# A change to a kernel

A Trainium2 kernel in raw Bass. Each change is traced through the code before it is run; then its result is given, and at the end why.

## The inputs

From the reference program:

~~~python
D_MODEL = 1024
BATCH = 1
SEQ = 1024
DEPTH = 2
CTX_LEN = 256
GRID_W = 64
D_BRANCH = D_MODEL // 2
N_EVEN = (DEPTH + 1) // 2
N_ODD = DEPTH // 2
POOL_WINDOWS = (2, 4, 8, 16)
POOL_GROUP = D_BRANCH // len(POOL_WINDOWS)
SHORT_CONV_W = 3
RWKV_HEAD = 64
RWKV_HEADS = D_BRANCH // RWKV_HEAD
D_DECAY_LORA = 32
D_AAA_LORA = 32
D_GATE_LORA = 96
CONF_CONV_W = 31
EVEN_IN = 6 * D_BRANCH
ODD_IN = 8 * D_BRANCH
NORM_EPS = 1e-6
LNX_EPS = 64e-5
CONF_LN_EPS = 1e-5
_first_inputs = first_inputs
_narrow_inputs = first_inputs
DEPTH_2 = 1
N_ATT_HEADS = 8
ATT_HEAD_DIM = 64
ATT_WIDTH = N_ATT_HEADS * ATT_HEAD_DIM
KV_LATENT = 128
IDX_HEADS = 4
IDX_DIM = 64
TOPK_MAX = 256
Q_BLOCK = 128
N_MLP_GROUPS = 8
MLP_GROUP_DIM = 64
MLP_WIDTH = N_MLP_GROUPS * MLP_GROUP_DIM
CHUNK = 128
MIX_WIDTH = ATT_WIDTH + MLP_WIDTH
D_FF = 2816
DEEPNORM_ALPHA = float((2 * DEPTH_2) ** 0.25)
DEEPNORM_BETA = float((8 * DEPTH_2) ** -0.25)
LN_EPS = 1e-5
_first_inputs_2 = second_inputs
def setup_inputs(seed=0):
    out = dict(first_inputs(seed))
    for name, value in second_inputs(seed + 1).items():
        if name != "x":
            out[name + "_2"] = value
    return out
def setup_inputs(seed=0):
    import zlib
    import numpy as np
    out = dict(_drawn_inputs(seed))
    spreads = {}
    factors = {'kv_norm_g_2': 2.745}
    for name, (base, spread) in spreads.items():
        noise = np.random.default_rng([zlib.crc32(name.encode()), seed]).standard_normal(out[name].shape)
        drawn = base * np.exp(spread * noise) if base else spread * noise
        out[name] = __import__('jax').numpy.asarray(drawn.astype(out[name].dtype))
    for name, factor in factors.items():
        out[name] = (out[name] * factor).astype(out[name].dtype)
    return out
~~~

## The kernel

This version passes the check below. Parts that the changes do not touch are left out, as marked.

~~~python
from contextlib import ExitStack, contextmanager
import itertools
import concourse.bass as bass
import numpy as np
from concourse import mybir
P = 128
D = 1024
KD = D // P
SEQ = 1024
CTX = 256
T = SEQ + CTX
DB = 512
JB = DB // P
LINE = 64
PAD_T = SEQ + 2 + CTX
# ... lines 16 to 22 left out
MAIN_CHUNKS = [(0, 512), (512, 512)]
# ... lines 24 to 27 left out
HALF = 64
# ... lines 29 to 42 left out
        self.base = 0
# ... lines 44 to 63 left out
def program(nc, A):
# ... lines 65 to 80 left out
    with root:
        def sb(ctx, name, shape):
            return ctx.enter_context(nc.sbuf_tensor(name, shape, fp32))
        def sem(name):
            return Sem(nc, root, name)
        def two_views(ctx, name, shape, dtypes=(fp32, fp32r)):
            at = -(-nc.sbuf_base // 32) * 32
            first = ctx.enter_context(nc.sbuf_tensor(name, shape, dtypes[0]))
            return first, nc.alloc_sbuf_tensor_at(name + "_again", shape, dtypes[1], offset=at)
        PS = root.enter_context(nc.psum_tensor("PS", [P, 8 * 512], fp32))
        def bank(b, n=512, at=0):
            return PS[:, b * 512 + at:b * 512 + at + n]
# ... lines 93 to 100 left out
        def v(name, j=0, n=1):
            return vec[:, VCOL[name] + j:VCOL[name] + j + n]
        dve_step, act_step, pool_step = sem("dve_step"), sem("act_step"), sem("pool_step")
# ... lines 104 to 113 left out
        landed = [sem(f"landed{s}") for s in range(4)]
        slot_in = [sem(f"slot_in{s}") for s in range(2)]
# ... lines 116 to 123 left out
            def _(pool):
                for q in credited:
                    pool.sem_inc(q.h, 1)
                    q.base += 1
                for e, i in EPS.items():
                    nc.gpsimd.memset(epsc[:, i:i + 1], e).then_inc(pool_step.h, 1)
                nc.gpsimd.memset(avg[:, :], 1.0 / D).then_inc(pool_step.h, 1)
        pool_step.base += 5
        STAT_BANKS = (6, 7, 2)
        squared, summed, totalled = sem("squared"), sem("summed"), sem("totalled")
# ... lines 134 to 183 left out
        sq_done, sum_done, std_done, norm_done, mean_done, cen_done = [
            sem(n) for n in ("sq_done", "sum_done", "std_done", "norm_done", "mean_done", "cen_done")]
        def eps_col(e):
            return epsc[:, EPS[e]:EPS[e] + 1]
        class Parts:
            def __init__(self, ctx, name, kt, width):
                self.high = ctx.enter_context(nc.sbuf_tensor(f"{name}_high", [P, kt, width], fp32r))
                self.low = ctx.enter_context(nc.sbuf_tensor(f"{name}_low", [P, kt, width], fp32r))
        def high_part(out, x):
            return nc.scalar.activation(out, x, ACT.Copy)
        def low_part(out, x, high):
            return nc.vector.tensor_tensor(out, x, high.bitcast(fp32), ALU.subtract)
        class Weights:
            def __init__(self, ctx, name, kt):
                self.raw, self.raw_rest = two_views(ctx, f"{name}_raw", [P, 2, kt, P])
                self.high = ctx.enter_context(nc.sbuf_tensor(f"{name}_wh", [P, 2, kt, P], fp32r))
# ... lines 200 to 236 left out
        rstd_ready, scaled, var_summed = sem("rstd_ready"), sem("scaled"), sem("var_summed")
# ... lines 238 to 495 left out
                    def _(sp):
                        for i, (gi, m) in enumerate(items):
                            if i >= 2 or not primed:
                                ring.load(sp, i // 2, i % 2, w_dram[m])
                            if i == 1:
                                head.on_sp(sp)
                        load_following(ring, sp, n_items, following)
                    @block.scalar
                    def _(act):
                        def finish(i):
                            gi, m = items[i]
                            if squares:
                                act.wait_ge(evacuated[i % 2].h, evacuated[i % 2].base + i // 2 + 1)
                                totals.square(act, gi, m)
                        steps = in_turn(n_items, lambda i: ring.cut_high(act, i // 2, i % 2), finish, primed, following)
                        head.lead_act(act)
                        next(steps)
                        head.on_act(act, [0])
                        for i, _ in enumerate(steps):
                            if i == 1:
                                head.on_act(act, range(1, len(chunks)))
                            norm.early_act(act, i, totalled.base)
# ... lines 518 to 572 left out
        def deepnorm_update(m, t, w, at, alpha=ALPHA):
            x = xT[:, m, t:t + w]
            return nc.vector.scalar_tensor_tensor(x, x, alpha, PS[:, at:at + w], ALU.mult, ALU.add)
        def in_e_stage(ring, parts, head, following):
# ... lines 577 to 579 left out
            PW = (SEQ // LINE) * LW + CTX + 16
# ... lines 581 to 639 left out
                    def _(pool):
                        nc.gpsimd.memset(pad[:, :], 0.0).then_inc(pool_step.h, 1)
# ... lines 642 to 822 left out
        conv_done, conf_done, y_ready = sem("conv_done"), sem("conf_done"), sem("y_ready")
        def mix_stage(u_first):
# ... lines 825 to 830 left out
            with ExitStack() as ctx:
# ... lines 832 to 846 left out
                heads_in = sb(ctx, "heads_in", [P, JB, COPIES])
                heads_out = sb(ctx, "heads_out", [COPIES, JB, P])
# ... lines 849 to 879 left out
                M = {n: sem("mx_" + n).h for n in names}
# ... lines 881 to 1153 left out
        def scan_stage():
            NC = P // HALF
# ... lines 1156 to 1168 left out
            with ExitStack() as ctx:
                tin = sb(ctx, "scan_tin", [P, 12, JB, P])
                AR = sb(ctx, "AR", [P, 2, 2, JB, NC, 2, HALF])
# ... lines 1172 to 1215 left out
                with nc.Block("scan") as block:
# ... lines 1217 to 1253 left out
                    def _(dve):
                        link = Link(dve, dve_step)
                        r, k_, vv, kk, ld, aa = range(6)
                        def decays(g, p, ds):
                            if g == 0:
                                dve.wait_ge(reset_in.h, reset_in.base + 16)
                                dve.wait_ge(pool_step.h, pool_step.base + 1)
# ... lines 1261 to 1290 left out
                        def operands(g, p):
                            if g:
                                dve.wait_ge(scan_in_sem.h, g * LOADS + scan_in_sem.base)
                            else:
                                dve.wait_ge(pool_step.h, pool_step.base + 4)
# ... lines 1296 to 1328 left out
                        def body(g, p, out):
# ... lines 1330 to 1340 left out
                            def pairs_turned(c, b):
                                src = PS[:, b * 512:(b + 2) * 512].rearrange("p (u t) -> p u t", t=HALF)
# ... lines 1343 to 1408 left out
                    def _(act):
# ... lines 1410 to 1425 left out
                        def identities():
                            act.wait_ge(loaded.h, loaded.base + 16)
                            act.wait_ge(pool_step.h, pool_step.base + 2)
# ... lines 1429 to 1439 left out
                        def body(g, p, out):
                            last = g == LAST
                            exps = [iter(()) if last else exponentials(g + 1, 1 - p, d) for d in range(2)]
                            def move(dst, src, done, n, ready):
                                act.wait_ge(S[done], n)
                                nc.scalar.activation(dst, src, ACT.Copy).then_inc(S[ready], 1)
# ... lines 1446 to 1494 left out
                    def _(pool):
                        def join_values(g):
                            if g:
                                pool.wait_ge(scan_in_sem.h, g * LOADS + scan_in_sem.base)
                            else:
                                pool.wait_ge(rkv_in.h, rkv_in.base + 32)
                            for d in range(2):
                                for c in range(NC):
                                    nc.gpsimd.tensor_copy(Vc[:, :, c, d], tin[:, 6 * d + 2, :, tokens(c, d)])\
                                        .then_inc(S["v_ready"], 1)
                        for n, x in enumerate((plog[:, :, :, :, :, :], LMB[:, :, :, :], LMK[:, :, :, :], ST[:, :, :, :])):
                            nc.gpsimd.memset(x, 0.0).then_inc(pool_step.h, 1)
                        join_values(0)
                        def body(g, p, out):
                            if g != LAST:
                                join_values(g + 1)
                        all_turns(body)
                    @block.tensor
                    def _(pe):
                        def turn_over(g, p, lo, hi):
# ... lines 1515 to 1518 left out
                            for n in range(lo, hi):
# ... lines 1520 to 1522 left out
                                for j in range(JB):
                                    src = (Vc[:, j], AR[:, p, 0, j], Bc[:, j], Kc[:, j])[m][:, c]
# ... lines 1525 to 1528 left out
                        def body(g, p, out):
# ... lines 1530 to 1545 left out
                            def spread(place, src, lhsT, rhs_, done):
                                for j, h, d in units:
                                    u, at = unit_at(j, h), halves[src(h, d)]
                                    b, n, to = place(h, d)
                                    ins = nc.tensor.matmul(bank(b, HALF, (n + j) * HALF)[halves[to]], lhsT[at, u],
                                                           rhs_[at, u], start=True, stop=True)
                                    if j == JB - 1:
                                        ins.then_inc(S[done], 1)
# ... lines 1554 to 1606 left out
                            def across(b, lhsT, rhs_, done, inc, start=True, stop=True, begin=False, at=0):
                                for j, h, d in units:
                                    hp = halves[h]
                                    ins = nc.tensor.matmul(bank(b + d, HALF, at + j * HALF)[hp], lhsT(j, h, d), rhs_(j, h, d),
                                                           start=start if not begin else j == 0, stop=stop,
                                                           skip_group_check=True)
                                    if inc and j == JB - 1:
                                        ins.then_inc(S[done], 1)
                            for c in range(NC):
                                end = last_turn and c == NC - 1
# ... lines 1617 to 1630 left out
                                if out is not None:
# ... lines 1632 to 1635 left out
                                    for j, h, d in units:
                                        hp = halves[h]
                                        ins = nc.tensor.matmul(bank(o_bank + d, HALF, c * 256 + j * HALF)[hp], ST[hp, d, j],
                                                               AR[hp, p, 1, j, c, d], start=j == 0,
                                                               stop=False, skip_group_check=True)
# ... lines 1641 to 1647 left out
                                if not end:
# ... lines 1649 to 1652 left out
                                if not end:
# ... lines 1654 to 1669 left out
                q.base += 16 * (LAST + 1)
            akk_in.base += 64
            rkv_in.base += 32
            slot_in[0].base += LOADS * LAST
            pool_step.base += 4
            stored[0].base += 32 * MAIN_TURNS
            o_ready.base += 4 * MAIN_TURNS
# ... lines 1677 to 1695 stand in the diff
                    def _(sp):
                        for j in range(JB):
                            for n in (OF, OB):
# ... lines 1699 to 1710 stand in the diff
                        def centred(j):
                            pe.wait_ge(rows_added.h, rows_added.base + j + 2)
                            if j >= 2:
                                pe.wait_ge(rows_kept.h, rows_kept.base + 2 * j - 2)
                            for c, (t, w) in enumerate(MAIN_CHUNKS):
                                last = nc.tensor.matmul(bank(2 * (j % 2) + c), centre[:, :], tin[:, j, OF, t:t + w], start=True,
                                                        stop=True)
# ... lines 1718 to 1743 stand in the diff
                        for j in range(JB):
                            dve.wait_ge(row_in[j].h, row_in[j].base + 32)
                            nc.vector.tensor_tensor(tin[:, j, OF], tin[:, j, OF], tin[:, j, OB], ALU.add)\
# ... lines 1747 to 1765 stand in the diff
                        for j in range(JB):
                            act.wait_ge(rows_centred.h, rows_centred.base + j + 1)
                            rows = PS[:, j % 2 * 1024:j % 2 * 1024 + SEQ]
                            if j >= 2:
                                act.wait_ge(heads_summed.h, heads_summed.base + j - 1)
                            nc.scalar.activation(sq[:, j % 2], rows, ACT.Square).then_inc(rows_kept.h, 1)
                            nc.scalar.activation(o[:, j], rows, ACT.Copy, scale=v("lnx_g", j)).then_inc(rows_kept.h, 1)
# ... lines 1773 to 1795 stand in the diff
            tiles += [(at + j, "shift", j) for at in (4, 8, 12) for j in range(JB)]
            tiles += [(j, "plain", j) for j in range(JB)]
            return tiles + [(ZC_AT + j, "silu", j) for j in range(JB)] + [(ZD_AT + j, "out", j) for j in range(JB)]
        def in_o_stage(ring, parts, head, u_first):
            HALF_TAPS = 15
            TAPS = 2 * HALF_TAPS + 1
            TAPS_A_TILE = 6
            tiles = in_o_order()
# ... lines 1804 to 1809 left out
            def chunks_of(m):
                return ALL_CHUNKS if tiles[m][0] < 12 else MAIN_CHUNKS
# ... lines 1812 to 1817 left out
            with ExitStack() as ctx:
# ... lines 1819 to 1824 left out
                def psum(m):
                    return PS[:, m % 2 * 1536:m % 2 * 1536 + span(m)]
                with nc.Block("in_o") as block:
                    @block.sync
                    def _(sp):
                        for m in range(2, n_tiles):
                            ring.load(sp, m // 2, m % 2, A["in_o"][tiles[m][0]])
                        for m, (tile, kind, j) in enumerate(tiles):
                            if kind == "plain" and j < U_AHEAD:
                                sp.wait_ge(stored[m % 2].h, stored[m % 2].base + 16 * (stores_ahead(m) + 1))
                                sp.dma_start(u_first[:, j], u_pad[j]).then_inc(landed[j].h, 16)
                    @block.gpsimd
                    def _(pool):
                        nc.gpsimd.memset(zpad[:, :, 0:1], 0.0)
                        nc.gpsimd.memset(zpad[:, :, SEQ + 1:SEQ + 3], 0.0)
                        nc.gpsimd.memset(zpad[:, :, PAD_T + 1:PAD_T + 2], 0.0).then_inc(pool_step.h, 1)
# ... lines 1841 to 1875 left out
                    def _(act):
                        def finish(m):
# ... lines 1878 to 1889 left out
                            if m == 2 * JB:
                                act.wait_ge(evacuated[1].h, evacuated[1].base + JB)
                                act.wait_ge(pool_step.h, pool_step.base + 1)
# ... lines 1893 to 1900 left out
                            if kind == "out":
                                act.wait_ge(y_ready.h, y_ready.base + j + 1)
# ... lines 1903 to 1905 left out
                            if kind == "shift":
                                mu = SHIFTED[tile // JB][1]
                                nc.scalar.activation(zmix[:, s], zpad[:, s, 1:PAD_T + 1], ACT.Copy,
                                                     scale=mu_rest[:, mu * 4 + j:mu * 4 + j + 1]).then_inc(rested.h, 1)
# ... lines 1910 to 1921 left out
                        for m, _ in enumerate(steps):
                            if m == MEAN_AFTER:
                                for c, (t, w) in enumerate(MAIN_CHUNKS):
                                    for j in range(JB):
                                        act.wait_ge(cen_done.h, cen_done.base + c * JB + j + 1)
                                        nc.scalar.activation(h[:, j, t:t + w], cv[:, j, t:t + w], ACT.Square)\
                                            .then_inc(sq_done.h, 1)
                            if m == VAR_AFTER:
                                for c in range(2):
                                    act.wait_ge(sum_done.h, sum_done.base + c + 1)
                                    nc.scalar.activation(cstd[:, c], bank(VAR_BANKS[c]), ACT.Sqrt, scale=float(D) / DB,
                                                         bias=eps_col(1e-5)).then_inc(std_done.h, 1)
# ... lines 1934 to 1943 left out
                    def _(dve):
# ... lines 1945 to 1972 left out
                        def finish(m):
# ... lines 1974 to 1983 left out
                            elif kind == "out":
# ... lines 1985 to 1988 left out
                                nc.vector.tensor_tensor(x, x, cv[:, j, :], ALU.mult).then_inc(y_ready.h, 1)
# ... lines 1990 to 1994 left out
                        for m, _ in enumerate(steps):
# ... lines 1996 to 2001 left out
                            if m == MEAN_AFTER:
                                assert taken == TAPS * JB
                                dve.wait_ge(conv_done.h, conv_done.base + TAPS * JB)
                                for c, (t, w) in enumerate(MAIN_CHUNKS):
                                    dve.wait_ge(mean_done.h, mean_done.base + c + 1)
                                    for j in range(JB):
                                        x = cv[:, j, t:t + w]
                                        nc.vector.scalar_tensor_tensor(x, bank(MEAN_BANKS[c]), -float(D) / DB, x,
                                                                       ALU.mult, ALU.add).then_inc(cen_done.h, 1)
                            if m == VAR_AFTER:
                                for c, (t, w) in enumerate(MAIN_CHUNKS):
                                    dve.wait_ge(std_done.h, std_done.base + c + 1)
                                    nc.vector.reciprocal(cstd[:, c], cstd[:, c]).then_inc(rstd_ready.h, 1)
                                    dve.wait_ge(rstd_ready.h, rstd_ready.base + 3 + c + 1)
                                    dve.wait_ge(cen_done.h, cen_done.base + JB * (c + 1))
# ... lines 2017 to 2038 left out
        def ffn_stage(name, ring, w_up, w_down, head, norm, is_last, following):
# ... lines 2040 to 2084 left out
            with ExitStack() as ctx:
                xh = ctx.enter_context(nc.sbuf_tensor(f"{name}_x_high", [P, 7, KH, 512], fp32r))
# ... lines 2087 to 2156 left out
                with nc.Block(name) as block:
# ... lines 2158 to 2193 left out
                    def _(pool):
                        def sums(q):
                            done = sums_done.base + 4 * (q - N_PLAIN)
                            pool.wait_ge(raw_in[q % 2].h, raw_in[q % 2].base + 64 * ((q - N_PLAIN) // 2 + 1))
                            a11, a12, a21, a22 = (slot(q, w) for w in ("A11", "A12", "S3", "A22"))
                            s1, s2, s4 = (slot(q, w) for w in ("S1", "S2", "S4"))
                            await_slot(pool, q, "S1")
                            nc.gpsimd.tensor_tensor(s1, a21, a22, ALU.add).then_inc(sums_done.h, 1)
                            await_slot(pool, q, "S2")
                            pool.wait_ge(sums_done.h, done + 1)
                            nc.gpsimd.tensor_tensor(s2, s1, a11, ALU.subtract).then_inc(sums_done.h, 1)
                            nc.gpsimd.tensor_tensor(a21, a11, a21, ALU.subtract).then_inc(sums_done.h, 1)
                            await_slot(pool, q, "S4")
                            pool.wait_ge(sums_done.h, done + 2)
                            nc.gpsimd.tensor_tensor(s4, a12, s2, ALU.subtract).then_inc(sums_done.h, 1)
                        sums(2)
                        for q in range(3, KF):
                            sums(q)
# ... lines 2212 to 2304 left out
                    def _(act):
                        def x_part(o, i, n):
                            high, bias = row(xh, o, i), row_bias(o, i)
# ... lines 2308 to 2606 left out
        def mixer_stage(mT, ring, head, following):
            NQ, NH = SEQ // P, 8
# ... lines 2609 to 2634 left out
            with ExitStack() as mixer:
# ... lines 2636 to 2685 left out
                with ExitStack() as ctx:
# ... lines 2687 to 2707 left out
                        return {"gate": mT[:, tile % 8 % 4 + 4, :], "value": vz[:, tile % 4, :], "latent": cT[:, :],
                                "query": mT[:, tile % 4, :]}[kind]
                    with nc.Block("in_2") as block:
                        @block.sync
                        def _(sp):
                            sp.dma_start(tri, A["tri"]).then_inc(S["mx_loaded"], 16)
                            sp.dma_start(neg, A["neg"]).then_inc(S["mx_loaded"], 16)
                            for half in range(2):
                                sp.dma_start(bsb[64 * half:64 * half + 64], A["gmlp_bs"][half].to_broadcast([64, 4, P]))\
                                    .then_inc(S["mx_loaded"], 16)
                            for m in range(n_tiles):
                                if m >= 2:
                                    ring.load(sp, m // 2, m % 2, A["w_in"][tiles[m][1]])
                                if m == 2:
                                    sp.wait_ge(evacuated[0].h, evacuated[0].base + 1)
                                    sp.dma_start(mT[64:P, 3, :], mT[0:64, 2, :]).then_inc(S["ki_doubled"], 16)
                                    sp.dma_start(scratch(4, 4), A["gmlp_ws"].rearrange("p (k g) t -> p k (g t)", g=2))\
                                        .then_inc(S["mx_loaded"], 16)
                            sp.wait_ge(w_low[0].h, w_low[0].base + n_tiles // 2)
                            sp.dma_start(uk, A["w_uk"].rearrange("p h d -> p (h d)")).then_inc(S["a_weights"], 16)
                            sp.dma_start(uv, A["w_uv"].rearrange("p h d -> p (h d)")).then_inc(S["a_weights"], 16)
                        @block.gpsimd
                        def _(pool):
                            head.on_pool(pool)
# ... lines 2732 to 2819 left out
                        def _(act):
# ... lines 2821 to 2854 left out
                            for m, _ in enumerate(steps):
# ... lines 2856 to 2874 left out
                                if m == KV_AFTER:
                                    for c in range(2):
                                        act.wait_ge(S["c_summed"], c + 1)
                                        nc.scalar.activation(std[:, c], bank(KV_BANKS[c]), ACT.Sqrt, scale=float(D) / P,
                                                             bias=eps_col(1e-5)).then_inc(S["c_std"], 1)
# ... lines 2880 to 2885 left out
                        def _(dve):
# ... lines 2887 to 2915 left out
                            for m, _ in enumerate(steps):
# ... lines 2917 to 2949 left out
                                if m == KV_AFTER + 1:
                                    for c, (t, w) in enumerate(MAIN_CHUNKS):
                                        dve.wait_ge(S["c_std"], c + 1)
                                        nc.vector.reciprocal(std[:, c], std[:, c]).then_inc(S["c_rstd"], 1)
# ... lines 2954 to 2969 left out
                spread = xT[:, 6:8, SEQ:T]
                def heads_out(j):
# ... lines 2972 to 3014 left out
                with nc.Block("attention") as block:
                    @block.sync
                    def _(sp):
                        sp.dma_start(causal[:, P:2 * P], A["later"]).then_inc(S["a_loaded"], 16)
                        sp.dma_start(xT[0:NH, 4:6, SEQ:T], A["heads_out"].rearrange("h (k j) t -> h k (j t)", k=2))\
                            .then_inc(S["a_loaded"], 16)
                        sp.wait_ge(S["a_keys"], NH // 2)
                        load_following(ring, sp, 0, following)
                    @block.tensor
                    def _(pe):
# ... lines 3025 to 3048 left out
                        def value(p):
# ... lines 3050 to 3053 left out
                            for k in range(b + 1):
                                for i in range(2):
                                    last = nc.tensor.matmul(bank(6 + b % 2, P, j * P)[64 * i:64 * i + 64],
                                                            vt[:, k, (2 * j + i) * 64:(2 * j + i) * 64 + 64],
                                                            pT[:, p % 2, k, i, :], start=k == 0, stop=k == b,
                                                            skip_group_check=True)
# ... lines 3060 to 3086 left out
                        pe.wait_ge(S["a_keys_ready"], NH // 2)
# ... lines 3088 to 3105 left out
                    def _(pool):
                        nc.gpsimd.memset(causal[:, 0:P], 0.0)
                        nc.gpsimd.memset(one_row[:, :], 1.0).then_inc(S["a_filled"], 1)
                    @block.scalar
                    def _(act):
# ... lines 3111 to 3113 left out
                        for j in range(NH // 2):
                            act.wait_ge(S["a_keys"], j + 1)
                            nc.scalar.activation(keys[:, j, :], PS[:, (4 + 2 * (j % 2)) * 512:(6 + 2 * (j % 2)) * 512], ACT.Copy,
                                                 scale=-0.125).then_inc(S["a_keys_ready"], 1)
# ... lines 3118 to 3127 left out
                        def exponent(n):
# ... lines 3129 to 3134 left out
                            nc.scalar.activation(pr[:, at:at + w], sm[:, at:at + w], ACT.Exp, bias=mn[:, n % 4:n % 4 + 1],
                                                 scale=-1.0, accum_out=rs[:, b % 2, h:h + 1]).then_inc(S["a_exp"], 1)
                        def inverse_turned(b):
                            t = place["turned", b, 0]
                            act.wait_ge(S["a_transposed"], t + 1)
                            nc.scalar.activation(rT[:, :], bank(4 + t % 2, P)[0:NH], ACT.Copy).then_inc(S["a_turned"], 1)
# ... lines 3141 to 3164 left out
                    def _(dve):
# ... lines 3166 to 3209 left out
                        def add(n):
                            b, at = n // NH, row_at(n)
                            w = (b + 1) * P
                            bias = scores(b) if b in selected else causal[:, 2 * P - w:2 * P]
# ... lines 3214 to 3220 left out
                        def invert(b):
                            dve.wait_ge(S["a_exp"], NH * b + NH)
                            nc.vector.reciprocal(rs[:, b % 2, :], rs[:, b % 2, :]).then_inc(S["a_inverse"], 1)
                        def rescale(b):
                            dve.wait_ge(S["a_value"], NH // 2 * (b + 1))
                            dve.wait_ge(S["a_turned"], place["spread", b, 0] + 1)
# ... lines 3227 to 3258 left out
        def mod_cols(w):
            scale, shift, _ = mods[w]
# ... lines 3261 to 3263 left out
        def setup_stage(ring, norm, first_tiles):
# ... lines 3265 to 3267 left out
            with ExitStack() as ctx:
# ... lines 3269 to 3274 left out
                rows_cleared, rows_made, rows_kept, cols_made = mean_done, cen_done, cen_ready, sq_ready
                with nc.Block("setup") as block:
                    @block.sync
                    def _(sp):
                        def load_ada(n):
                            ks = slice(n * pair_k, (n + 1) * pair_k)
                            sp.dma_start(ada[:, ks], A["ada_first"][:, ks]).then_inc(ada_in[n].h, 16)
                        sp.dma_start(vec[:, :], A["vecs"]).then_inc(consts_in.h, 16)
                        sp.dma_start(xT[:, :, SEQ:T], A["ctx"]).then_inc(ctx_in.h, 16)
                        for n in range(PIECES):
                            ks = slice(n * pair_k, (n + 1) * pair_k)
                            sp.dma_start(xT[:, ks, 0:SEQ], A["x"][:, ks]).then_inc(x_in[n].h, 16)
                        load_ada(0)
                        load_ada(1)
                        sp.dma_start(ident[:, :], A["ident"]).then_inc(ident_in.h, 16)
                        for m in range(2):
                            ring.load(sp, 0, m, first_tiles[m])
                        load_ada(2)
                        load_ada(3)
                    @block.scalar
                    def _(act):
                        act.wait_ge(consts_in.h, consts_in.base + 16)
                        nc.scalar.activation(cs[:, :, :], vec[:, VCOL["c"]:VCOL["c"] + 2 * KD].rearrange("p (w k) -> p w k", w=2),
                                             ACT.Silu).then_inc(act_step.h, 1)
                        act.wait_ge(ctx_in.h, ctx_in.base + 16)
                        for n in range(KD):
                            if n % pair_k == 0:
                                act.wait_ge(x_in[n // pair_k].h, x_in[n // pair_k].base + 16)
                            totals.square(act, 0, n)
                        for m in range(2):
                            ring.cut_high(act, 0, m)
                        act.wait_ge(totalled.h, totalled.base + len(ALL_CHUNKS))
                        norm.lead_act(act)
                        act.wait_ge(rows_made.h, rows_made.base + 1)
                        nc.scalar.activation(mod_rows[:, :], bank(ROWS_BANK), ACT.Copy).then_inc(rows_kept.h, 1)
                    @block.tensor
                    def _(pe):
                        def mod_products(n):
                            pe.wait_ge(ada_in[n].h, ada_in[n].base + 16)
                            for k in range(n * pair_k, (n + 1) * pair_k):
                                for q in range(4):
                                    last = nc.tensor.matmul(bank(ROWS_BANK)[32 * q:32 * q + 2], cs[:, :, k],
                                                            ada[:, k, q * 512:q * 512 + 512], start=k == 0, stop=k == KD - 1,
                                                            skip_group_check=True)
# ... lines 3319 to 3323 left out
                        pe.wait_ge(pool_step.h, pool_step.base)
# ... lines 3325 to 3328 left out
                        pe.wait_ge(rows_kept.h, rows_kept.base + 1)
# ... lines 3330 to 3333 left out
                    def _(dve):
# ... lines 3335 to 3348 left out
                        scale, shift, gate = mods["e"]
# ... lines 3350 to 3376 left out
        with ExitStack() as seam:
            norm_o = Norm(sb(seam, "norm_o_std", [P, 3, 512]), "norm_o", ALL_CHUNKS, 1e-6, False, *mod_cols("o"), False, 1)
            with ExitStack() as even:
                yT = sb(even, "yT_e", [P, KD, T])
                combine_stage("out_e", ring, A["out_e"], yT, ALL_CHUNKS, [(0,), (1, 2)], gated_update(mods["e"][2]), True, norm_o,
# ... lines 3382 to 3389 left out
        with ExitStack() as seam:
            std = sb(seam, "norm_std", [P, 2, 512])
            ring = Weights(seam, "ring_b", KD)
            final_norm = Norm(std, "final_norm", MAIN_CHUNKS, 1e-6, False, lambda k, c: v("final_g", k), None, True, 1)
            with ExitStack() as odd:
                yT = sb(odd, "yT", [P, KD, SEQ])
                rwkv_out_stage(yT, ring, A["out_o"])
                combine_stage("out_o", ring, A["out_o"], yT, MAIN_CHUNKS, BY_CHUNK, gated_update(mods["o"][2]), True, final_norm,
                              True, A["ffn1_up"])
            ln1 = Norm(std, "ln1", MAIN_CHUNKS, 1e-5, True, lambda k, c: v("ln1_g_2", k), lambda k, c: v("ln1_b_2", k), True, 1)
            ffn_stage("ffn1", ring, A["ffn1_up"], A["ffn1_down"], final_norm, ln1, False, [A["w_in"][7], A["w_in"][5]])
            ln2 = Norm(std, "ln2", MAIN_CHUNKS, 1e-5, True, lambda k, c: v("ln2_g_2", k), lambda k, c: v("ln2_b_2", k), True, 1)
            with ExitStack() as mixer:
                mT = sb(mixer, "mT", [P, KD, SEQ])
                mixer_stage(mT, ring, ln1, A["w_out"])
                combine_stage("out_2", ring, A["w_out"], mT, MAIN_CHUNKS, BY_CHUNK, deepnorm_update, False, ln2, True, A["ffn2_up"])
            ln3 = Norm(std, "ln3", MAIN_CHUNKS, 1e-5, True, lambda k, c: v("ln3_g_2", k), lambda k, c: v("ln3_b_2", k), True, 1)
            ffn_stage("ffn2", ring, A["ffn2_up"], A["ffn2_down"], ln2, ln3, True, None)
def constants():
    i = np.arange(P)
    same_head = (i[:, None] // 64 == i[None, :] // 64)
    before = (i[:, None] < i[None, :])
    eye = np.eye(P)
    heads = np.zeros((P, JB, 2 * JB))
    for j in range(JB):
        heads[i, j, 2 * j + i // 64] = 1
# ... lines 3416 to 3421 stand in the diff
    row, col = h[:, None], h[None, :]
    both = lambda m: np.concatenate([m, m.T]) * 1.0
    lower = [((row >> lv) % 2 == 1) & ((col >> lv) == (row >> lv) - 1) for lv in range(N_LEVELS)]
    eye64 = row == col
    masks = [both(row < col), both((row < col) | eye64), both(lower[0].T), both(eye64)]
    masks += [both(lower[1] | eye64)]
    masks += [both(x | eye64) for m in lower[2:] for x in (m, m.T)]
    counts = []
    for w in POOL_WINDOWS:
        for length in (LINE, CTX):
            t = np.arange(length)
            lo, hi = np.clip(t - w // 2, 0, length), np.clip(t - w // 2 + w, 0, length)
            counts.append(1.0 / (hi - lo))
# ... lines 3435 to 3441 stand in the diff
def kernel(**inputs):
    import concourse.bacc as bacc
    from concourse.bass_utils import run_bass_kernel_spmd
    g = {k: np.asarray(a) for k, a in inputs.items()}
    def tiles(w, order=None):
        k, n = w.shape
        t = w.reshape(k // P, P, n // P, P).transpose(2, 1, 0, 3)
# ... lines 3449 to 3453 left out
    a = {"vecs": np.concatenate([columns(g[n]) for n, _ in VECS], axis=1)}
# ... lines 3455 to 3458 left out
    a["ada"] = np.concatenate([g["ada_w_e"][0][:, 2 * D:], g["ada_w_o"][0]], axis=1).T.reshape(32, P, D)
    a["c_rows"] = np.stack([g["c"][0], g["c_ctx"]])[None]
# ... lines 3461 to 3465 left out
    a["low1"] = by_k(np.concatenate([g[n][0, d] for n in ("w1", "a1") for d in range(2)], axis=1))
    a["low2"] = np.concatenate([g[n][0, d] for n in ("w2", "a2") for d in range(2)], axis=0)
    a["low1_g"], a["low2_g"] = by_k(g["g1"][0]), g["g2"][0]
    for n in (1, 2):
        up = [tiles(g[f"ffn{n}_w{m}_2"][0]) for m in (1, 3)]
        a[f"ffn{n}_up"] = np.stack(up, axis=1).reshape(2 * KF, P, KD, P)
        a[f"ffn{n}_down"] = g[f"ffn{n}_w2_2"][0].reshape(KF, P, D)
    w_in = g["w_in_2"][0]
    pad = np.zeros((D, IN_TILES_2 * P - w_in.shape[1]), w_in.dtype)
    a["w_in"] = tiles(np.concatenate([w_in[:, :964], pad, w_in[:, 964:]], axis=1))
# ... lines 3476 to 3484 left out
    A = {n: nc.dram_tensor("in_" + n, x.shape, fp32, kind="ExternalInput").ap() for n, x in a.items()}
# ... lines 3486 to 3490 left out
~~~

## The check

Each version is built for the chip and then run in the instruction-level simulator with its race detector on. The run must end, and the outputs must be finite and agree with the reference within bounds. A version can fail by a data race, a semaphore race, a deadlock, NaN or inf, wrong values, a read of memory that it has not written, or a refusal by the build. The simulator fills memory that was never written with NaN and refuses most reads of bytes that still belong to an earlier tile.

## Change 1, to the kernel above

~~~diff
--- before.py
+++ after.py
@@ -1677,19 +1677,22 @@
         def rwkv_out_stage(yT, ring, following):
             OF, OB, BON, GZ = range(4)
             NH = 2 * JB
-            turns = [(c, j) for c in range(2) for j in range(JB)]
-            row_in, side_in = landed, slot_in
+            RO_W, RO_CHUNKS = 256, 4
+            COPIES = 32 * (RO_CHUNKS - 1) + NH
+            SPREAD_AT = (6, 0, 2, 4)
+            row_in, side_in = landed, slot_in + [squared, scaled]
             rows_added, rows_centred, rows_kept, heads_summed = norm_done, mean_done, sq_done, sum_done
-            heads_spread, rows_scaled = cen_done, y_ready
+            heads_spread, rows_gated = cen_done, y_ready
             with ExitStack() as ctx:
                 tin = sb(ctx, "ro_tin", [P, JB, 4, SEQ])
                 o = sb(ctx, "ro_o", [P, JB, SEQ])
                 sq = sb(ctx, "ro_sq", [P, 2, SEQ])
-                rstd = sb(ctx, "ro_rstd", [NH, SEQ])
+                rstd, rstd_rest = two_views(ctx, "ro_rstd", [COPIES, RO_W])
+                rstd_high = ctx.enter_context(nc.sbuf_tensor("ro_rstd_high", [COPIES, RO_W], fp32r))
                 centre = sb(ctx, "ro_centre", [P, P])
                 head_ones = sb(ctx, "ro_head_ones", [P, P])
-                heads_in = sb(ctx, "ro_heads_in", [P, JB, NH])
-                heads_out = sb(ctx, "ro_heads_out", [NH, JB, P])
+                heads_in = sb(ctx, "ro_heads_in", [P, JB, COPIES])
+                heads_out, heads_out_r = two_views(ctx, "ro_heads_out", [COPIES, JB, P])
                 heads_in_place = sem("ro_heads")
                 with nc.Block("rwkv_out") as block:
                     @block.sync
@@ -1699,12 +1702,12 @@
                                 sp.dma_start(tin[:, j, n], scan_out[n][:, j]).then_inc(row_in[j].h, 16)
                             if j == 0:
                                 sp.dma_start(head_ones[:, :], A["head_ones"]).then_inc(heads_in_place.h, 16)
-                                sp.dma_start(heads_in[:, :, :], A["heads_in"]).then_inc(heads_in_place.h, 16)
-                                sp.dma_start(heads_out[:, :, :], A["heads_out"]).then_inc(heads_in_place.h, 16)
+                                sp.dma_start(heads_in[:, :, :], A["heads_in_4"]).then_inc(heads_in_place.h, 16)
+                                sp.dma_start(heads_out[:, :, :], A["heads_out_4"]).then_inc(heads_in_place.h, 16)
                         load_following(ring, sp, 0, following)
                         for j in range(JB):
                             for n, src in ((BON, bonus_o[j]), (GZ, gate_o[j])):
-                                sp.dma_start(tin[:, j, n], src).then_inc(side_in[j // 2].h, 16)
+                                sp.dma_start(tin[:, j, n], src).then_inc(side_in[j].h, 16)
                         sp.dma_start(yT[:, JB:2 * JB, :], conf_out[:].rearrange("j p t -> p j t")).then_inc(loaded.h, 16)
                     @block.tensor
                     def _(pe):
@@ -1718,26 +1721,44 @@
                             last.then_inc(rows_centred.h, 1)
                         def squares_summed(j):
                             pe.wait_ge(rows_kept.h, rows_kept.base + 2 * j + 2)
-                            for c, (t, w) in enumerate(MAIN_CHUNKS):
-                                last = nc.tensor.matmul(bank(4 + c)[0:NH], heads_in[:, j, :], sq[:, j % 2, t:t + w],
-                                                        start=j == 0, stop=j == JB - 1, skip_group_check=True)
+                            for c in range(RO_CHUNKS):
+                                at, end = 32 * c, min(32 * c + 32, COPIES)
+                                last = nc.tensor.matmul(bank(5, RO_W)[at:end], heads_in[:, j, at:end],
+                                                        sq[:, j % 2, c * RO_W:c * RO_W + RO_W], start=j == 0,
+                                                        stop=j == JB - 1, skip_group_check=True)
                             last.then_inc(heads_summed.h, 1)
+                        def spread(j):
+                            for n, c in enumerate((0, 2, 1, 3)):
+                                at, out = slice(32 * c, 32 * c + NH), bank(SPREAD_AT[j] + c // 2, RO_W, c % 2 * RO_W)
+                                nc.tensor.matmul(out, heads_out_r[at, j, :], rstd_high[at, :], start=True, stop=False)
+                                last = nc.tensor.matmul(out, heads_out_r[at, j, :], rstd_rest[at, :], start=False, stop=True)
+                            last.then_inc(heads_spread.h, 1)
                         pe.wait_ge(heads_in_place.h, 48)
                         centred(0)
                         for j in range(1, JB):
                             centred(j)
                             squares_summed(j - 1)
                         squares_summed(JB - 1)
-                        for n, (c, j) in enumerate(turns):
-                            t, w = MAIN_CHUNKS[c]
-                            pe.wait_ge(rstd_ready.h, rstd_ready.base + c + 1)
-                            if n >= 2:
-                                pe.wait_ge(rows_scaled.h, rows_scaled.base + n - 1)
-                            nc.tensor.matmul(bank(6 + n % 2), heads_out[:, j, :], rstd[:, t:t + w], start=True, stop=True)\
-                                .then_inc(heads_spread.h, 1)
+                        pe.wait_ge(rows_kept.h, rows_kept.base + 2 * JB)
+                        pe.wait_ge(std_done.h, std_done.base + 1)
+                        pe.wait_ge(pool_step.h, pool_step.base + 1)
+                        pe.wait_ge(rstd_ready.h, rstd_ready.base + 1)
+                        for j in range(JB):
+                            spread(j)
+                    @block.gpsimd
+                    def _(pool):
+                        pool.wait_ge(heads_in_place.h, 48)
+                        nc.gpsimd.tensor_copy(heads_out_r[:, :, :], heads_out[:, :, :]).then_inc(pool_step.h, 1)
                     @block.vector
                     def _(dve):
                         link = Link(dve, dve_step)
+                        def gate_early(j):
+                            o_row, bon_row, gate = o[:, j], tin[:, j, BON], tin[:, j, GZ]
+                            dve.wait_ge(side_in[j].h, side_in[j].base + 32)
+                            nc.vector.scalar_tensor_tensor(bon_row, bon_row, v("lnx_b", j), gate, ALU.add, ALU.mult)\
+                                .then_inc(rows_gated.h, 1)
+                            dve.wait_ge(rows_kept.h, rows_kept.base + 2 * j + 2)
+                            nc.vector.tensor_tensor(o_row, o_row, gate, ALU.mult).then_inc(rows_gated.h, 1)
                         dve.wait_ge(heads_in_place.h, 48)
                         nc.vector.scalar_tensor_tensor(centre[:, :], head_ones[:, :], -1.0 / 64, ident[:, :], ALU.mult,
                                                        ALU.add).then_inc(rows_added.h, 1)
@@ -1747,19 +1768,20 @@
                                 .then_inc(rows_added.h, 1)
                         for m in range(2):
                             ring.cut_low(dve, 0, m)
-                        for c, (t, w) in enumerate(MAIN_CHUNKS):
-                            dve.wait_ge(std_done.h, std_done.base + c + 1)
-                            nc.vector.reciprocal(rstd[:, t:t + w], rstd[:, t:t + w]).then_inc(rstd_ready.h, 1)
-                        for n, (c, j) in enumerate(turns):
-                            t, w = MAIN_CHUNKS[c]
-                            x = o[:, j, t:t + w]
-                            dve.wait_ge(heads_spread.h, heads_spread.base + n + 1)
-                            dve.wait_ge(rows_kept.h, rows_kept.base + 2 * j + 2)
-                            nc.vector.tensor_tensor(x, x, bank(6 + n % 2), ALU.mult).then_inc(rows_scaled.h, 1)
-                            dve.wait_ge(rows_scaled.h, rows_scaled.base + n + 1)
-                            dve.wait_ge(side_in[j // 2].h, side_in[j // 2].base + 64)
-                            link(nc.vector.scalar_tensor_tensor(x, x, v("lnx_b", j), tin[:, j, BON, t:t + w], ALU.add, ALU.add))
-                            link(nc.vector.tensor_tensor(yT[:, j, t:t + w], x, tin[:, j, GZ, t:t + w], ALU.mult))
+                        gate_early(0)
+                        gate_early(1)
+                        dve.wait_ge(std_done.h, std_done.base + 1)
+                        link(nc.vector.reciprocal(rstd[:, :], rstd[:, :]))
+                        link(nc.vector.tensor_copy(rstd_high[:, :], rstd[:, :]))
+                        low_part(rstd_rest[:, :], rstd[:, :], rstd_high[:, :]).then_inc(rstd_ready.h, 1)
+                        gate_early(2)
+                        gate_early(3)
+                        for j in range(JB):
+                            at = SPREAD_AT[j] * 512
+                            dve.wait_ge(heads_spread.h, heads_spread.base + j + 1)
+                            dve.wait_ge(rows_gated.h, rows_gated.base + 2 * j + 2)
+                            link(nc.vector.tensor_tensor(o[:, j], o[:, j], PS[:, at:at + SEQ], ALU.mult))
+                            link(nc.vector.tensor_tensor(yT[:, j, 0:SEQ], o[:, j], tin[:, j, BON], ALU.add))
                         link.end()
                     @block.scalar
                     def _(act):
@@ -1773,23 +1795,23 @@
                         for m in range(2):
                             ring.cut_high(act, 0, m)
                         act.wait_ge(heads_summed.h, heads_summed.base + JB)
-                        for c, (t, w) in enumerate(MAIN_CHUNKS):
-                            nc.scalar.activation(rstd[:, t:t + w], bank(4 + c)[0:NH], ACT.Sqrt, scale=1.0 / 64,
-                                                 bias=eps_col(64e-5)[0:NH]).then_inc(std_done.h, 1)
+                        nc.scalar.activation(rstd[:, :], bank(5, RO_W)[0:COPIES], ACT.Sqrt, scale=1.0 / 64,
+                                             bias=eps_col(64e-5)[0:COPIES]).then_inc(std_done.h, 1)
                         act.wait_ge(loaded.h, loaded.base + 16)
             loaded.base += 16
             for q in row_in:
                 q.base += 32
             for q in side_in:
-                q.base += 64
+                q.base += 32
             rows_added.base += JB + 1
             rows_centred.base += JB
             rows_kept.base += 2 * JB
             heads_summed.base += JB
-            std_done.base += 2
-            rstd_ready.base += 2
-            heads_spread.base += 2 * JB
-            rows_scaled.base += 2 * JB
+            std_done.base += 1
+            rstd_ready.base += 1
+            heads_spread.base += JB
+            rows_gated.base += 2 * JB
+            pool_step.base += 1
         def in_o_order():
             P1_AT, P2_AT, ZC_AT, ZD_AT = 20, 24, 16, 28
             tiles = [(at + j, kind, j) for j in range(JB) for at, kind in ((P2_AT, "gate"), (P1_AT, "conv"))]
@@ -3416,6 +3438,9 @@
     heads_3 = np.zeros((P, JB, 64 + 2 * JB))
     for at in (0, 32, 64):
         heads_3[:, :, at:at + 2 * JB] = heads
+    heads_4 = np.zeros((P, JB, 96 + 2 * JB))
+    for at in (0, 32, 64, 96):
+        heads_4[:, :, at:at + 2 * JB] = heads
     reset = np.ones((P, JB, P))
     reset[:, :, 0::HALF] = 0
     h = np.arange(HALF)
@@ -3435,7 +3460,8 @@
     counts = np.concatenate(counts).reshape(1, JB, LINE + CTX)
     f = lambda a: np.ascontiguousarray(np.asarray(a, np.float32))
     return {"ident": f(eye), "head_ones": f(same_head), "tri": f(before + eye),
-            "heads_in": f(heads), "heads_out": f(heads.transpose(2, 1, 0)),
+            "heads_in_4": f(heads_4), "heads_out_4": f(heads_4.transpose(2, 1, 0)),
+            "heads_out": f(heads.transpose(2, 1, 0)),
             "heads_in_3": f(heads_3), "heads_out_3": f(heads_3.transpose(2, 1, 0)),
             "neg": f(np.where(before, NEG, 0.0)), "later": f(np.where(before, -NEG, 0.0)), "reset": f(reset), "masks": f(np.stack(masks, axis=1)),
             "inv_count": f(np.broadcast_to(counts, (P, JB, LINE + CTX)))}
~~~

### Trace

1. Hunks in order.
   - Setup: `RO_W=256`, `RO_CHUNKS=4`, `COPIES=32*3+8=104`, and `SPREAD_AT=(6,0,2,4)`. `side_in` becomes `slot_in + [squared, scaled]`. New `rstd`/`rstd_rest` views [104,256], `rstd_high`, `heads_in` [128,4,104], and `heads_out`/`heads_out_r` views [104,4,128].
   - Sync: new DRAM constants, and one side semaphore per j.
   - PE: sums go to four quadrants of bank 5; `spread` is in fp32r into banks 6,7 / 0,1 / 2,3 / 4,5.
   - Pool: a copy makes the fp32r heads, using `pool_step`.
   - DVE: `gate_early`, one reciprocal, the high/rest split, and two operations per j.
   - ACT: one Sqrt over 104 partitions.
   - Bases: side 32, std 1, rstd 1, spread 4, gated 8, pool 1.
   - Constants: `heads_4` replaces `heads_in`.

2. Shapes. `heads_4` is (128, 4, 96+8=104), with copies of the 8 columns at 0, 32, 64 and 96. Its transpose is (104,4,128). Both match the tiles. `a`'s entries become DRAM tensors by name; whether the dictionary merge of `constants()` is unchanged is left out, but new names such as these enter the same returned dictionary. `A["heads_out"]` is still needed by attention and is kept. No other printed line reads `A["heads_in"]`.

3. Space per partition: the old `rstd` was 4096 B and the new pair is 1024+1024. `heads_in` goes from 128 B to 1664 B, and `heads_out` stays 2048 B. Net is 512 B less, up to alignment.

4. Variance sums. For c=0, columns 0:32 go to bank 5 partitions 0:32; c=1 and c=2 likewise; for c=3, `min(128,104)` gives 96:104. Together partitions 0..103 of 256 columns are all written, padding columns being zeros. Does one quadrant's `start` wipe another's sum? The Trainium skill puts the zero region at the bank times the quadrants written, so each c owns its bits; j=0 starts and j=1..3 accumulate. Sqrt then reads `bank(5, RO_W)[0:COPIES]`, with padding giving sqrt(6.4e-4), so the reciprocal is finite.

5. Does the sum feed the right rows? Partition 32c+2j+h holds head (j,h) for times 256c..256c+255. In `spread`, the lhsT slice 32c:32c+8 at j selects rows 2j and 2j+1 and broadcasts them over each head's 64 partitions. The output is bank `SPREAD_AT[j]+c//2`, offset `c%2*256`, which is column 256c of `PS[:, at:at+SEQ]`. For j=0: c=0 is 3072, c=2 is 3584, c=1 is 3328, c=3 is 3840. The mapping is exact.

6. Accumulation in `spread`: c=0 and c=1 share a bank. Group c=0 has both matmuls issued before c=1's `start=True`, so clearing bits loses no data. The order (0,2,1,3) also matters: different row tiles must not write one bank at once. Issue runs c0 high, c0 rest in bank A, then c2 high, c2 rest in bank B, then c1 in A. The two c2 products share a row group and stand between; MATMULs start and complete in program order. The next j moves to other banks. Row start 96 is among the tile positions 0/32/64/96 that the skill lists. The builder's own check on it is unseen, which leaves a small doubt.

7. Bank ownership. Banks 0..3 hold `centred` rows, read by ACT; PE waits `rows_kept.base + 2*JB`, the eighth ACT increment, before any spread. Bank 5 is read by Sqrt; PE waits `std_done.base + 1`. Banks 6,7 and 4 have no other use in this block. DVE reads the pair of j only after `heads_spread.base + j + 1`, and later spreads go elsewhere, so dropping the old `rows_scaled` wait leaves no overwrite.

8. fp32r operands. `heads_out_r` is written by the Pool copy after `heads_in_place` 48, which means all three DMAs in full, and PE waits `pool_step.base + 1`. Pool accesses SBUF only. `rstd_high` is written by `tensor_copy`, and `rstd_rest` by `low_part`, which overwrites `rstd`'s bytes element for element. Is the DVE chain ordered? Reciprocal and copy each pass through `link`, whose body is left out, though it carries same-engine dependencies elsewhere in this block. PE waits `rstd_ready.base + 1`, attached to the last of the three. ACT wrote `rstd` before, closed by `std_done`.

9. `gate_early(j)`. The first operation waits `side_in[j].base + 32`: BON 16 plus GZ 16, the complete count for that j, so no partial count satisfies it. The second waits `rows_kept.base + 2j+2`, the ACT write of `o[:, j]`. The increments are 2 per j, total 8; the final loop waits 2j+2, covering both products. The final multiply is linked before the add. Algebra: (o*r + b + BON)*GZ equals o*GZ*r + (BON+b)*GZ.

10. Reused semaphores. `squared` and `scaled` were compute counters; no printed line of this stage uses them otherwise, since it runs no norm. The loop adds 32 to both bases, equal to two DMAs. Could `final_norm`, built before this stage, have captured a base? Its body is left out. The printed bases are read at use, and other norm semaphores already move in this stage. The skill advises a dedicated DMA semaphore that is 0 at first use; here the base offset accounts for a prior value, and no other increment is in flight. This is residual risk, with no shown failure.

11. Progress. SP issues side loads after `load_following`, which waits on nothing from `gate_early`. DVE's early gates need side DMAs and ACT's first rows; ACT's loop needs PE `centred`/sums, and those need `rows_added`, issued earlier on DVE. Sqrt needs `heads_summed` 4, from PE before its new waits. Pool needs only DMAs. Nothing forms a cycle.

12. Bases at the end: std 1, rstd 1, spread 4, gated 8, pool 1 and rows_added 5 all match the increments. `slot_in` falls from 64 to 32 each, also matching.

13. Weighing: no fault is established. The riskiest new access is spread's reuse of banks 0..5, closed by `pe.wait_ge(rows_kept.h, rows_kept.base + 2 * JB)` and `pe.wait_ge(std_done.h, std_done.base + 1)`. What remains is the unseen code around `squared`/`scaled` and the builder's view of row start 96. The forecast is a pass.

Verdict before the run: it passes the check (chance of passing: 81 in 100).

### Result

The version failed with a data race.

~~~text
PsumBankConflict: PSUM bank conflict (core 0): PE WRITE(PS) and the earlier PE WRITE(PS) both use PSUM bank 6, partitions 0-31, and nothing orders them: the earlier instruction is PE instruction #12126 and engine PE is only synchronized with PE instructions through #12124. PSUM collision: two Tensor Engine matmuls from different row tiles (stationary operands at SBUF partitions 0 and 32, tiling mode 32x128) write the same PSUM bank quadrant (partitions 0-127 and 0-127) without ordering. The PE array runs different row tiles of one tiling mode concurrently; on trn2 this is NRT error 1004 (PSUM_COLLISION) at 4 or more fp32 columns per matmul and silently wrong sums at 1-2 columns.
Prior Instruction I-17966 :  PE Matmult out=[dt.float32@PS_set+3072:[[4096, 128], [1, 256]]] in=[dt.float32r@ro_rstd_again_17896_set:[[256, 8], [1, 256]], dt.float32r@ro_heads_out_again_17897_set:[[512, 8], [1, 128]]] start_tensor_calc=False stop_tensor_calc=True tile_size=(32, 128) tile_position=(0, 0) 
Current Instruction I-17969 :  PE Matmult out=[dt.float32@PS_set+3328:[[4096, 128], [1, 256]]] in=[dt.float32r@ro_rstd_high_set+8192:[[256, 8], [1, 256]], dt.float32r@ro_heads_out_again_17897_set+16384:[[512, 8], [1, 128]]] start_tensor_calc=True stop_tensor_calc=False tile_size=(32, 128) tile_position=(32, 0) 
~~~

## Why change 1 failed

Another version passed the same check. Against the failing version (the hunks that bear on the fault; 3 others are left out):

~~~diff
--- before.py
+++ after.py
@@ -1678,7 +1678,7 @@
             OF, OB, BON, GZ = range(4)
             NH = 2 * JB
             RO_W, RO_CHUNKS = 256, 4
-            COPIES = 32 * (RO_CHUNKS - 1) + NH
+            ROWS = RO_CHUNKS * NH
             SPREAD_AT = (6, 0, 2, 4)
             row_in, side_in = landed, slot_in + [squared, scaled]
             rows_added, rows_centred, rows_kept, heads_summed = norm_done, mean_done, sq_done, sum_done
@@ -1687,12 +1687,12 @@
                 tin = sb(ctx, "ro_tin", [P, JB, 4, SEQ])
                 o = sb(ctx, "ro_o", [P, JB, SEQ])
                 sq = sb(ctx, "ro_sq", [P, 2, SEQ])
-                rstd, rstd_rest = two_views(ctx, "ro_rstd", [COPIES, RO_W])
-                rstd_high = ctx.enter_context(nc.sbuf_tensor("ro_rstd_high", [COPIES, RO_W], fp32r))
+                rstd, rstd_rest = two_views(ctx, "ro_rstd", [ROWS, RO_W])
+                rstd_high = ctx.enter_context(nc.sbuf_tensor("ro_rstd_high", [ROWS, RO_W], fp32r))
                 centre = sb(ctx, "ro_centre", [P, P])
                 head_ones = sb(ctx, "ro_head_ones", [P, P])
-                heads_in = sb(ctx, "ro_heads_in", [P, JB, COPIES])
-                heads_out, heads_out_r = two_views(ctx, "ro_heads_out", [COPIES, JB, P])
+                heads_in = sb(ctx, "ro_heads_in", [P, JB, RO_CHUNKS, ROWS])
+                heads_out, heads_out_r = two_views(ctx, "ro_heads_out", [ROWS, JB, RO_CHUNKS, P])
                 heads_in_place = sem("ro_heads")
                 with nc.Block("rwkv_out") as block:
                     @block.sync
@@ -1722,16 +1722,15 @@
                         def squares_summed(j):
                             pe.wait_ge(rows_kept.h, rows_kept.base + 2 * j + 2)
                             for c in range(RO_CHUNKS):
-                                at, end = 32 * c, min(32 * c + 32, COPIES)
-                                last = nc.tensor.matmul(bank(5, RO_W)[at:end], heads_in[:, j, at:end],
-                                                        sq[:, j % 2, c * RO_W:c * RO_W + RO_W], start=j == 0,
-                                                        stop=j == JB - 1, skip_group_check=True)
+                                last = nc.tensor.matmul(bank(5, RO_W)[0:ROWS], heads_in[:, j, c, :],
+                                                        sq[:, j % 2, c * RO_W:c * RO_W + RO_W],
+                                                        start=j == 0 and c == 0, stop=j == JB - 1 and c == RO_CHUNKS - 1)
                             last.then_inc(heads_summed.h, 1)
                         def spread(j):
-                            for n, c in enumerate((0, 2, 1, 3)):
-                                at, out = slice(32 * c, 32 * c + NH), bank(SPREAD_AT[j] + c // 2, RO_W, c % 2 * RO_W)
-                                nc.tensor.matmul(out, heads_out_r[at, j, :], rstd_high[at, :], start=True, stop=False)
-                                last = nc.tensor.matmul(out, heads_out_r[at, j, :], rstd_rest[at, :], start=False, stop=True)
+                            for c in range(RO_CHUNKS):
+                                out = bank(SPREAD_AT[j] + c // 2, RO_W, c % 2 * RO_W)
+                                nc.tensor.matmul(out, heads_out_r[:, j, c, :], rstd_high[:, :], start=True, stop=False)
+                                last = nc.tensor.matmul(out, heads_out_r[:, j, c, :], rstd_rest[:, :], start=False, stop=True)
                             last.then_inc(heads_spread.h, 1)
                         pe.wait_ge(heads_in_place.h, 48)
                         centred(0)
@@ -3438,9 +3437,9 @@
     heads_3 = np.zeros((P, JB, 64 + 2 * JB))
     for at in (0, 32, 64):
         heads_3[:, :, at:at + 2 * JB] = heads
-    heads_4 = np.zeros((P, JB, 96 + 2 * JB))
-    for at in (0, 32, 64, 96):
-        heads_4[:, :, at:at + 2 * JB] = heads
+    heads_4 = np.zeros((P, JB, 4, 4 * 2 * JB))
+    for c in range(4):
+        heads_4[:, :, c, c * 2 * JB:(c + 1) * 2 * JB] = heads
     reset = np.ones((P, JB, P))
     reset[:, :, 0::HALF] = 0
     h = np.arange(HALF)
@@ -3460,7 +3459,7 @@
     counts = np.concatenate(counts).reshape(1, JB, LINE + CTX)
     f = lambda a: np.ascontiguousarray(np.asarray(a, np.float32))
     return {"ident": f(eye), "head_ones": f(same_head), "tri": f(before + eye),
-            "heads_in_4": f(heads_4), "heads_out_4": f(heads_4.transpose(2, 1, 0)),
+            "heads_in_4": f(heads_4), "heads_out_4": f(heads_4.transpose(3, 1, 2, 0)),
             "heads_out": f(heads.transpose(2, 1, 0)),
             "heads_in_3": f(heads_3), "heads_out_3": f(heads_3.transpose(2, 1, 0)),
             "neg": f(np.where(before, NEG, 0.0)), "later": f(np.where(before, -NEG, 0.0)), "reset": f(reset), "masks": f(np.stack(masks, axis=1)),
~~~

In `spread(j)` the failing version slices both operands with `at = slice(32 * c, 32 * c + NH)`, so c selects a row tile: stationary partitions 0, 64, 32, 96 in issue order. `bank(SPREAD_AT[j] + c // 2, RO_W, c % 2 * RO_W)` puts c=0 and c=1 into the same bank.

For j=0, c=0 ends with I-17966 at PS column 3072 (bank 6, tile position (0, 0)). The two c=2 matmuls go to bank 7. I-17969 is c=1's high product at column 3328: bank 6 again, tile position (32, 0). Disjoint columns do not help. No wait separates the two.

The deciding rule is in the message and on the PSUM page: different row tiles may not write one bank at once, and software must order them. On a chip the page gives error 1004 at four or more columns, and these matmuls have 256. Whether the two intervening c=2 matmuls leave an overlap there is not run.

The repair packs the 32 rows as `ROWS = RO_CHUNKS * NH`. The c-th `heads_4` block fills only its eight columns. Every spread reads `heads_out_r[:, j, c, :]` and `rstd_high[:, :]` from partition 0. Only one row tile remains, so this is a cure.

The trace in hindsight. Step 6 went wrong. It named the rule, "different row tiles must not write one bank at once", and then closed it with "MATMULs start and complete in program order". Ordered starts and ends do not exclude overlap. The TensorE page says matmuls in distinct row groups run concurrently, with starts about 4 ns apart.

Step 6 also took two c=2 matmuls as a separation; they sit in a third row tile, and nothing waits on them. Printing the slice starts 0, 64, 32, 96 beside the banks 6, 7, 6, 7 would have shown two unordered pairs per j. The reordering in `enumerate((0, 2, 1, 3))` spaces the writes but adds no synchronization.

Step 13 then chose the reuse of banks 0 to 5 as the riskiest access, though the exposed pair lay inside `spread` itself. The remaining recounts hold: 512 B less space, columns 3072, 3328, 3584 and 3840, and the base increments.

To carry over. When a change starts matmul operands at different 32-partition offsets, list row tile, tiling mode and PSUM bank quadrant for each matmul; two row tiles of one tiling mode that write the same bank quadrant need a real wait or an explicit drain between them, since program order and intervening matmuls are neither.
